# A change to a kernel

A Trainium2 kernel in Tile. Each change is traced through the code before it is run; then its result is given, and at the end why.

## The inputs

From the reference program:

~~~python
D_MODEL = 1024
BATCH = 1
SEQ = 1024
DEPTH = 1
D_INNER = 2 * D_MODEL
D_ATTN = D_INNER // 2
D_SSM = D_INNER - D_ATTN
SB_HEAD_DIM = 64
SB_HEADS = D_ATTN // SB_HEAD_DIM
SSM_HEAD_DIM = 64
SSM_HEADS = D_SSM // SSM_HEAD_DIM
SSM_GROUPS = 2
SSM_STATE = 128
CONV_WIDTH = 4
SSD_CHUNK = 128
Q_BLOCK = 128
NORM_EPS = 1e-6
D_XBC = D_SSM + 2 * SSM_GROUPS * SSM_STATE
D_PROJ = 4 * D_ATTN + D_XBC + SSM_HEADS + D_SSM
DT_MIN = 1e-3
DT_MAX = 1e-1
kernel_name = "hybrid_stickbreak_ssd_layer"
_drawn_inputs = setup_inputs
def setup_inputs(seed: int = 0) -> dict:
    key = jax.random.key(seed)
    ks = jax.random.split(key, 16)
    f = jnp.float32
    nrm = jax.random.normal
    x = nrm(ks[0], (BATCH, SEQ, D_MODEL), f)
    c = nrm(ks[1], (BATCH, D_MODEL), f)
    w_ada = nrm(ks[2], (DEPTH, D_MODEL, 3 * D_MODEL), f) * D_MODEL ** -0.5
    b_ada = 0.02 * nrm(ks[3], (DEPTH, 3 * D_MODEL), f)
    norm_in_gain = 1.0 + 0.1 * nrm(ks[4], (DEPTH, D_MODEL), f)
    w_in = nrm(ks[5], (DEPTH, D_MODEL, D_PROJ), f) * D_MODEL ** -0.5
    conv_w = nrm(ks[6], (DEPTH, CONV_WIDTH, D_XBC), f) * CONV_WIDTH ** -0.5
    conv_b = 0.02 * nrm(ks[7], (DEPTH, D_XBC), f)
    dt0 = jnp.exp(jax.random.uniform(ks[8], (DEPTH, SSM_HEADS), f, math.log(DT_MIN), math.log(DT_MAX)))
    dt_bias = dt0 + jnp.log(-jnp.expm1(-dt0))
    a_log = jnp.log(jax.random.uniform(ks[9], (DEPTH, SSM_HEADS), f, 1.0, 16.0))
    d_skip = 1.0 + 0.1 * nrm(ks[10], (DEPTH, SSM_HEADS), f)
    sb_norm_gain = 1.0 + 0.1 * nrm(ks[11], (DEPTH, D_ATTN), f)
    ssm_norm_gain = 1.0 + 0.1 * nrm(ks[12], (DEPTH, D_SSM), f)
    w_out = nrm(ks[13], (DEPTH, D_INNER, D_MODEL), f) * D_INNER ** -0.5
    norm_f_gain = 1.0 + 0.1 * nrm(ks[14], (D_MODEL,), f)
    return {"x": x, "c": c, "w_ada": w_ada, "b_ada": b_ada, "norm_in_gain": norm_in_gain,
            "w_in": w_in, "conv_w": conv_w, "conv_b": conv_b, "dt_bias": dt_bias,
            "a_log": a_log, "d_skip": d_skip, "sb_norm_gain": sb_norm_gain,
            "ssm_norm_gain": ssm_norm_gain, "w_out": w_out, "norm_f_gain": norm_f_gain}
def setup_inputs(seed=0):
    import zlib
    import numpy as np
    out = dict(_drawn_inputs(seed))
    spreads = {}
    factors = {'conv_b': 7.982, 'd_skip': 4.35}
    for name, (base, spread) in spreads.items():
        noise = np.random.default_rng([zlib.crc32(name.encode()), seed]).standard_normal(out[name].shape)
        drawn = base * np.exp(spread * noise) if base else spread * noise
        out[name] = jnp.asarray(drawn.astype(out[name].dtype))
    for name, factor in factors.items():
        out[name] = (out[name] * factor).astype(out[name].dtype)
    return out
~~~

## The kernel

This version passes the check below.

~~~python
from contextlib import ExitStack
import concourse.bass as bass
import concourse.tile as tile
from concourse import mybir
from concourse.masks import make_identity
from concourse._compat import with_exitstack
F32 = mybir.dt.float32
F32R = mybir.dt.float32r
AF = mybir.ActivationFunctionType
ALU = mybir.AluOpType
AX = mybir.AxisListType
P = 128
S = 1024
D = 1024
KT = 8
TB = 8
HALF = 512
DP = 6672
EPS = 1e-6
C_Q, C_K, C_V, C_Z, C_XBC, C_DT, C_ZS = 0, 1024, 2048, 3072, 4096, 5632, 5648
@with_exitstack
def hybrid_layer_kernel(
    ctx: ExitStack,
    tc: tile.TileContext,
    x: bass.AP,
    c: bass.AP,
    w_ada: bass.AP,
    b_ada: bass.AP,
    norm_in_gain: bass.AP,
    w_in: bass.AP,
    conv_w: bass.AP,
    conv_b: bass.AP,
    dt_bias: bass.AP,
    a_log: bass.AP,
    d_skip: bass.AP,
    sb_norm_gain: bass.AP,
    ssm_norm_gain: bass.AP,
    w_out: bass.AP,
    norm_f_gain: bass.AP,
    out: bass.AP,
):
    nc = tc.nc
    V, A, G, T, SP = nc.vector, nc.scalar, nc.gpsimd, nc.tensor, nc.sync
    pinned = [False]
    def K(ins):
        return tc.keep_in_program_order(ins) if pinned[0] else ins
    cp = ctx.enter_context(tc.tile_pool(name="cp", bufs=1))
    hp = ctx.enter_context(tc.tile_pool(name="hp", bufs=1))
    wp = ctx.enter_context(tc.tile_pool(name="wp", bufs=2))
    sp = ctx.enter_context(tc.tile_pool(name="sp", bufs=2))
    dr = ctx.enter_context(tc.tile_pool(name="dr", bufs=1, space=bass.MemoryType.DRAM))
    pj = ctx.enter_context(tc.tile_pool(name="pj", bufs=2, space=bass.MemoryType.PSUM))
    pz = ctx.enter_context(tc.tile_pool(name="pz", bufs=3, space=bass.MemoryType.PSUM))
    pt = ctx.enter_context(tc.tile_pool(name="pt", bufs=2, space=bass.MemoryType.PSUM))
    pv = ctx.enter_context(tc.tile_pool(name="pv", bufs=1, space=bass.MemoryType.PSUM))
    uid = [0]
    def mk(pool, tag, shape, dtype=F32, bufs=None):
        uid[0] += 1
        kw = {} if bufs is None else {"bufs": bufs}
        return pool.tile(shape, dtype, tag=tag, name=f"{tag}_{uid[0]}", **kw)
    def const(name, shape, dtype=F32):
        return cp.tile(shape, dtype, tag=name, name=name)
    def big(dtype=F32):
        return mk(sp, "big", [P, S], dtype, bufs=8)
    def duo(dtype=F32):
        return mk(sp, "be", [P, 2, S], dtype, bufs=4)
    def bank(pool, tag):
        return mk(pool, tag, [P, HALF])
    rows = mk(sp, "cbm", [P, 2, P], bufs=2)[:, 0, :]
    SP.dma_start(rows[0:8, :], c.rearrange("o (k p) -> (o k) p", p=P))
    SP.dma_start(rows[8:24, :], b_ada[:, 0:2048].rearrange("o (k p) -> (o k) p", p=P))
    SP.dma_start(rows[24:32, :], norm_in_gain.rearrange("o (k p) -> (o k) p", p=P))
    ident = const("ident", [P, P])
    make_identity(nc, ident)
    ones = const("ones", [P, P])
    G.memset(ones, 1.0)
    eps_t = const("eps_t", [P, 2])
    G.memset(eps_t[:, 0:1], EPS)
    G.memset(eps_t[:, 1:2], 4.0 * EPS)
    pr = bank(pv, "pv")
    K(T.transpose(pr[:, :32], rows[0:32, :], ident[0:32, 0:32]))
    cols = const("cols", [P, P])
    V.tensor_copy(cols[:, 0:32], pr[:, :32])
    cact = const("cact", [P, 8])
    A.activation(cact, cols[:, 0:8], AF.Tanh, scale=0.5)
    V.scalar_tensor_tensor(cact, cact, 1.0, cols[:, 0:8], op0=ALU.add, op1=ALU.mult)
    V.tensor_scalar_mul(cact, cact, 0.5)
    def late_consts():
        tri = const("tri", [P, P])
        G.affine_select(out=tri, in_=ones, compare_op=ALU.is_ge, fill=0.0, base=0,
                        pattern=[[1, P]], channel_multiplier=-1)
        tmp4 = mk(sp, "st", [P, 4, P], bufs=2)
        trigt = tmp4[:, 0, :]
        G.affine_select(out=trigt, in_=ones, compare_op=ALU.is_gt, fill=0.0, base=0,
                        pattern=[[-1, P]], channel_multiplier=1)
        rowb = tmp4[:, 1, :]
        G.dma_start(rowb[0:48, :], conv_w.rearrange("o t (k p) -> (o t k) p", p=P))
        G.dma_start(rowb[48:60, :], conv_b.rearrange("o (k p) -> (o k) p", p=P))
        G.dma_start(rowb[60:68, :], sb_norm_gain.rearrange("o (k p) -> (o k) p", p=P))
        G.dma_start(rowb[68:76, :], ssm_norm_gain.rearrange("o (k p) -> (o k) p", p=P))
        dsk = const("dsk", [8, 2])
        G.dma_start(dsk, d_skip.rearrange("o (k e) -> (o k) e", e=2))
        dtb = const("dtb", [P, 16])
        G.dma_start(dtb, dt_bias.broadcast_to([P, 16]))
        alog = const("alog", [P, 16])
        V.tensor_copy(alog[:, 0:1], gsc[:, KT - 1:KT])
        G.dma_start(alog, a_log.broadcast_to([P, 16]))
        dsk_rows = tmp4[0:8, 2, :]
        V.tensor_copy(dsk_rows.rearrange("k (e r) -> k e r", e=2),
                      dsk.unsqueeze(2).broadcast_to([8, 2, 64]))
        pr = bank(pv, "pv")
        K(T.transpose(pr[:, :76], rowb[0:76, :], ident[0:76, 0:76]))
        V.tensor_copy(cols[:, 32:108], pr[:, :76])
        pr = bank(pv, "pv")
        K(T.transpose(pr[:, :8], dsk_rows, ident[0:8, 0:8]))
        dcol = const("dcol", [P, 8])
        V.tensor_copy(dcol, pr[:, :8])
        cw = const("cw", [P, 60])
        V.tensor_scalar_mul(cw, cols[:, 32:92], 0.5)
        aneg = const("aneg", [P, 16])
        A.activation(aneg, alog, AF.Exp)
        V.tensor_scalar_mul(aneg, aneg, -1.0)
        return tri, trigt, tmp4[:, 3, :], dtb, dcol, cw, aneg
    def run(gen):
        for _ in gen:
            pass
    def chain(*gens):
        for g_ in gens:
            yield from g_
    def weave(*parts, until_first=False):
        live = [[g_, tot, 0.0] for g_, tot in parts]
        head = live[0]
        while live if not until_first else head in live:
            it = min(live, key=lambda z: z[2] / z[1])
            try:
                it[2] += next(it[0])
            except StopIteration:
                live.remove(it)
    h_hi, h_lo = [None] * KT, [None] * KT
    def wtile(dtype, tag):
        return mk(wp, tag, [P, 544], dtype, bufs={"raw": 2, "whi": 4, "wlo": 4}[tag])
    def split(raw, n, lo_eng=None):
        hi, lo = wtile(F32R, "whi")[:, :n], wtile(F32R, "wlo")[:, :n]
        if pinned[0]:
            V.tensor_copy(hi, raw[:, :n])
        else:
            A.copy(hi, raw[:, :n])
        (lo_eng or G).tensor_tensor(lo, raw[:, :n], hi.bitcast(F32), op=ALU.subtract)
        return hi, lo
    last_w = [None]
    def load_f(col, tag="raw"):
        halves = []
        for g in range(2):
            raw = wtile(F32, tag)[:, :HALF]
            last_w[0] = SP.dma_start(raw.rearrange("p (k f) -> p k f", f=P),
                                     w_in[0][g * HALF:(g + 1) * HALF, col:col + P]
                                     .rearrange("(k p) f -> p k f", p=P))
            halves.append(raw)
        return halves
    def split_f(halves):
        return [split(raw, HALF) for raw in halves]
    def mm_f(ps, wts, k, b):
        ws = slice(k % 4 * P, (k % 4 + 1) * P)
        whi, wlo = wts[k // 4]
        for n, (w, h) in enumerate(((whi, h_hi[k]), (whi, h_lo[k]), (wlo, h_hi[k]))):
            K(T.matmul(ps, w[:, ws], h[:, b * HALF:(b + 1) * HALF],
                       start=(k == 0 and n == 0), stop=(k == KT - 1 and n == 2)))
    def inproj_f(col, evac):
        wts = split_f(load_f(col))
        for b in range(2):
            ps = bank(pj, "pj")
            for k in range(KT):
                mm_f(ps, wts, k, b)
                yield 0.7
            evac(b, ps)
    def inproj_v(vc, with_dt, v_tiles, dt_raw):
        n = 272 if with_dt else 256
        wts = {}
        for k0 in range(0, KT, 2):
            raw = wtile(F32, "raw")
            rv = raw[:, :2 * n].rearrange("p (k f) -> p k f", f=n)
            rs = slice(k0 * P, (k0 + 2) * P)
            SP.dma_start(rv[:, :, :256], w_in[0][rs, C_V + vc * 256:C_V + (vc + 1) * 256]
                         .rearrange("(k p) f -> p k f", p=P))
            if with_dt:
                SP.dma_start(rv[:, :, 256:272], w_in[0][rs, C_DT:C_DT + 16]
                             .rearrange("(k p) f -> p k f", p=P))
            whi, wlo = split(raw, 2 * n)
            for k in range(2):
                wts[k0 + k] = (whi, wlo, slice(k * n, (k + 1) * n))
        for i in range(TB):
            ps = bank(pj, "pj")
            ts_ = slice(i * P, (i + 1) * P)
            for k in range(KT):
                whi, wlo, ws = wts[k]
                K(T.matmul(ps[:, :n], h_hi[k][:, ts_], whi[:, ws], start=(k == 0), stop=False))
                K(T.matmul(ps[:, :n], h_hi[k][:, ts_], wlo[:, ws], start=False, stop=False))
                K(T.matmul(ps[:, :n], h_lo[k][:, ts_], whi[:, ws], start=False, stop=(k == KT - 1)))
                if k == 3:
                    yield 1.4
            for j in range(2):
                A.copy(v_tiles[j][:, i * P:(i + 1) * P], ps[:, j * P:(j + 1) * P])
            if with_dt:
                V.tensor_tensor(dt_raw[:, i, :], ps[:, 256:272], dtb, op=ALU.add)
            yield 1.4
    def v_alloc():
        return [mk(sp, "v", [P, S], bufs=3) for _ in range(2)]
    xt = [None] * TB
    ssq = const("ssq", [P, TB])
    rstd = const("rstd", [P, TB])
    shc = const("shc", [P, 8])
    gsc = const("gsc", [P, 8])
    ind = const("ind", [P, 1])
    V.tensor_reduce(ind, ident.rearrange("p (q r) -> p q r", r=32)[:, :, 0], axis=AX.X, op=ALU.add)
    cact32 = mk(sp, "st", [P, KT, 32], bufs=2)
    V.tensor_copy(cact32, cact.unsqueeze(2).broadcast_to([P, KT, 32]))
    def load_x(i):
        xt[i] = big()
        SP.dma_start(xt[i], x[0, i * P:(i + 1) * P, :])
    def load_ada(k):
        pair = []
        for s in range(2):
            n = 2 * k + s
            if n == 15:
                aw = duo()[:, 0].rearrange("p (k s f) -> p k s f", s=2, f=P)
            elif n < 8:
                tag = f"h{'hl'[s]}{7 - k}"
                aw = hp.tile([P, 4, 2, P], F32, tag=tag, name=f"aw{n}")
            else:
                tag, bufs = (("bc", 4), ("v", 3), ("bc", 4), ("v", 3), ("bc", 4), ("v", 3),
                             ("bc", 4))[n - 8]
                aw = mk(sp, tag, [P, 4, 2, P], bufs=bufs)
            for e in range(2):
                SP.dma_start(aw[:, :, e, :],
                             w_ada[0][4 * s * P:4 * (s + 1) * P, e * D + k * P:e * D + (k + 1) * P]
                             .rearrange("(k p) f -> p k f", p=P))
            pair.append(aw)
        return pair
    aws = [None] * KT
    first = []
    aws[0] = load_ada(0)
    for i in range(4):
        load_x(i)
    for col, tag in ((10, "raw"), (8, "wlo")):
        first.append(load_f(C_XBC + col * P, tag))
    for k in (1, 2):
        aws[k] = load_ada(k)
    for i in range(4, TB):
        load_x(i)
    for k in range(3, KT):
        aws[k] = load_ada(k)
    def norm_x(i):
        junk = mk(sp, "om", [P, 1028], bufs=2)
        A.activation(junk[:, :S], xt[i], AF.Square, accum_out=ssq[:, i:i + 1])
        A.activation(rstd[:, i:i + 1], ssq[:, i:i + 1], AF.Sqrt, scale=1.0 / D, bias=eps_t[:, 0:1])
        V.reciprocal(rstd[:, i:i + 1], rstd[:, i:i + 1])
        V.tensor_scalar_mul(xt[i], xt[i], rstd[:, i:i + 1])
    def ada_cols(k):
        pa = bank(pv, "pv") if k % 2 == 0 else bank(pz, "pz")
        for kk in range(KT):
            q = kk % 4
            K(T.matmul(pa[32 * q:32 * q + 32, 0:256], cact32[:, kk, :],
                     aws[k][kk // 4][:, q].rearrange("p s f -> p (s f)"),
                     start=(kk < 4), stop=(kk >= 4)))
        rws = mk(sp, "cbm", [P, 2, P], bufs=2)
        V.tensor_copy(rws.rearrange("p s f -> p (s f)"), pa[:, 0:256])
        for s in range(2):
            K(T.matmul(pa[:, 256 + s:257 + s], rws[:, s, :], ind, start=True, stop=True))
        V.tensor_tensor(shc[:, k:k + 1], pa[:, 256:257], cols[:, 8 + k:9 + k], op=ALU.add)
        V.tensor_tensor(gsc[:, k:k + 1], pa[:, 257:258], cols[:, 16 + k:17 + k], op=ALU.add)
        V.tensor_scalar(gsc[:, k:k + 1], gsc[:, k:k + 1], 1.0, cols[:, 24 + k:25 + k],
                        op0=ALU.add, op1=ALU.mult)
    hfs = duo()
    n_mod = [0]
    def modulate(k, hb):
        if hb == 0:
            h_hi[k] = hp.tile([P, S], F32R, tag=f"hh{k}", name=f"hh{k}")
            h_lo[k] = hp.tile([P, S], F32R, tag=f"hl{k}", name=f"hl{k}")
        ptt = bank(pt, "pt")
        for q in range(4):
            i = hb * 4 + q
            K(T.transpose(ptt[:, q * P:(q + 1) * P], xt[i][:, k * P:(k + 1) * P], ident))
        sl = slice(hb * HALF, (hb + 1) * HALF)
        n_mod[0] += 1
        hf = hfs[:, n_mod[0] // 2 % 2, n_mod[0] % 2 * HALF:(n_mod[0] % 2 + 1) * HALF]
        A.activation(hf, ptt, AF.Identity, scale=gsc[:, k:k + 1], bias=shc[:, k:k + 1])
        V.tensor_copy(h_hi[k][:, sl], hf)
        (G if hb else V).tensor_tensor(h_lo[k][:, sl], hf, h_hi[k][:, sl].bitcast(F32), op=ALU.subtract)
    def mm_h(k, hb):
        ws = slice(k * P, (k + 1) * P)
        sl = slice(hb * HALF, (hb + 1) * HALF)
        for n, (w, h) in enumerate(((0, h_hi[k]), (1, h_hi[k]), (0, h_lo[k]))):
            for ps, wt in ((ps_c, first[0]), (ps_b, first[1])):
                K(T.matmul(ps[hb], wt[w][:, ws], h[:, sl],
                         start=(k == 0 and n == 0), stop=(k == KT - 1 and n == 2)))
    WARM = 24
    ps_c = [bank(pj, "pj"), bank(pj, "pj")]
    ps_b = [bank(pz, "pz"), bank(pz, "pz")]
    ada_cols(0)
    for i in range(4):
        norm_x(i)
    wlos = duo(F32R)
    for n in range(2):
        whi, wlo = mk(sp, "sq", [P, S], F32R, bufs=2), wlos[:, n]
        for g, raw in enumerate(first[n]):
            sl = slice(g * HALF, (g + 1) * HALF)
            V.tensor_copy(whi[:, sl], raw)
            (V if n else G).tensor_tensor(wlo[:, sl], raw, whi[:, sl].bitcast(F32), op=ALU.subtract)
        first[n] = (whi, wlo)
    modulate(0, 0)
    for n in range(WARM):
        K(T.matmul(ps_b[1][:, :P], xt[0][:, :P], ones, start=True, stop=True))
    ada_cols(1)
    modulate(1, 0)
    mm_h(0, 0)
    ada_cols(2)
    modulate(2, 0)
    mm_h(1, 0)
    for i in range(4, TB):
        norm_x(i)
    modulate(0, 1)
    ada_cols(3)
    mm_h(2, 0)
    modulate(1, 1)
    mm_h(0, 1)
    modulate(2, 1)
    mm_h(1, 1)
    for k in range(3, KT):
        modulate(k, 0)
        modulate(k, 1)
        if k + 1 < KT:
            ada_cols(k + 1)
        if k == 3:
            mm_h(2, 1)
        else:
            mm_h(k - 1, 0)
            mm_h(k - 1, 1)
    mm_h(KT - 1, 0)
    mm_h(KT - 1, 1)
    tri, trigt, acT, dtb, dcol, cw, aneg = late_consts()
    def conv_in(u, b, ps):
        A.copy(u[:, 3 + b * HALF:3 + (b + 1) * HALF], ps)
    def conv_buf():
        u = mk(sp, "om", [P, 1028], bufs=2)
        G.memset(u[:, 0:3], 0.0)
        return u
    def conv_post(j, u, dst):
        V.tensor_scalar(dst, u[:, 3:3 + S], cw[:, 36 + j:37 + j], cw[:, 48 + j:49 + j],
                        op0=ALU.mult, op1=ALU.add)
        for tap in range(2, -1, -1):
            V.scalar_tensor_tensor(dst, u[:, tap:tap + S], cw[:, 12 * tap + j:12 * tap + j + 1],
                                   dst, op0=ALU.mult, op1=ALU.add)
        th = mk(sp, "th", [P, S], bufs=1)
        A.activation(th, dst, AF.Tanh)
        V.scalar_tensor_tensor(dst, th, 1.0, dst, op0=ALU.add, op1=ALU.mult)
    def conv_tile(j, dst):
        box = []
        def evac(b, ps):
            if b == 0:
                box.append(conv_buf())
            conv_in(box[0], b, ps)
        yield from inproj_f(C_XBC + j * P, evac)
        conv_post(j, box[0], dst)
    u_d = dr.tile([KT, P, S], F32, tag="u_d", name="u_d")
    y_d = dr.tile([KT, P, S], F32, tag="y_d", name="y_d")
    sq_s = mk(sp, "sq", [P, S], bufs=2)
    xs = [None] * 8
    Cg, Bg = [None, None], [None, None]
    Cg[0] = mk(sp, "bc", [P, S], bufs=4)
    Bg[0] = mk(sp, "bc", [P, S], bufs=4)
    for j, ps, dst in ((10, ps_c, Cg[0]), (8, ps_b, Bg[0])):
        u = conv_buf()
        for b in range(2):
            conv_in(u, b, ps[b])
        conv_post(j, u, dst)
    v_cur = v_alloc()
    tmp3 = mk(sp, "st", [P, 4, P], bufs=2)
    dt_raw = tmp3[:, 3, :].rearrange("p (i h) -> p i h", h=16)
    run(inproj_v(0, True, v_cur, dt_raw))
    def xs_tiles(js):
        for j in js:
            xs[j] = big()
            yield from conv_tile(j, xs[j])
    def bc_tiles(g):
        Cg[g] = mk(sp, "bc", [P, S], bufs=4)
        yield from conv_tile(10 + g, Cg[g])
        Bg[g] = mk(sp, "bc", [P, S], bufs=4)
        yield from conv_tile(8 + g, Bg[g])
    dt_f = dt_raw.rearrange("p i h -> p (i h)")
    ex = tmp3[:, 0, :]
    V.scalar_tensor_tensor(ex, dt_f, -1.0, dt_f, op0=ALU.mult, op1=ALU.min)
    A.activation(ex, ex, AF.Exp)
    den = tmp3[:, 1, :]
    V.tensor_scalar_add(den, ex, 2.0)
    V.reciprocal(den, den)
    V.tensor_tensor(ex, ex, den, op=ALU.mult)
    usq = den
    V.tensor_tensor(usq, ex, ex, op=ALU.mult)
    ser = tmp3[:, 2, :]
    NT = 10
    V.tensor_scalar(ser, usq, 1.0 / (2 * NT + 1), 1.0 / (2 * NT - 1), op0=ALU.mult, op1=ALU.add)
    for n in range(NT - 2, -1, -1):
        V.tensor_tensor(ser, ser, usq, op=ALU.mult)
        V.tensor_scalar_add(ser, ser, 1.0 / (2 * n + 1))
    V.tensor_tensor(ser, ser, ex, op=ALU.mult)
    dt_t = const("dt_t", [P, TB, 16])
    dt_tf = dt_t.rearrange("p i h -> p (i h)")
    V.tensor_scalar(dt_tf, dt_f, 0.0, None, op0=ALU.max)
    V.scalar_tensor_tensor(dt_tf, ser, 2.0, dt_tf, op0=ALU.mult, op1=ALU.add)
    ld = tmp3[:, 1, :].rearrange("p (i h) -> p i h", h=16)
    ldf = ld.rearrange("p i h -> p (i h)")
    V.tensor_tensor(ld, dt_t, aneg.unsqueeze(1).broadcast_to([P, TB, 16]), op=ALU.mult)
    pr = bank(pt, "pt")
    K(T.matmul(pr[:, 0:P], tri, ldf, start=True, stop=True))
    K(T.matmul(pr[:, P:2 * P], trigt, ldf, start=True, stop=True))
    K(T.matmul(pr[:, 2 * P:3 * P], ldf, tri, start=True, stop=True))
    acum = const("acum", [P, TB, 16])
    V.tensor_copy(acum.rearrange("p i h -> p (i h)"), pr[:, 0:P])
    dte = const("dte", [P, TB, 16])
    A.activation(dte.rearrange("p i h -> p (i h)"), pr[:, P:2 * P], AF.Exp)
    V.tensor_copy(acT, pr[:, 2 * P:3 * P])
    acT_d = dr.tile([P, P], F32, tag="acT_d", name="acT_d")
    A.dma_start(acT_d, acT)
    run(xs_tiles(range(0, 4)))
    def ssd_group(g):
        Ct, Bt = Cg[g], Bg[g]
        st = None
        hs = slice(8 * g, 8 * g + 8)
        for ch in range(TB):
            ts_ = slice(ch * P, (ch + 1) * P)
            am = duo().rearrange("p u (h t) -> p u h t", t=P)
            abc, m = am[:, 0], am[:, 1]
            r0 = ch * 16 + 8 * g
            A.dma_start(abc, acT_d[r0:r0 + 8, :].unsqueeze(0).broadcast_to([P, 8, P]))
            for h in range(8):
                V.tensor_scalar(m[:, h, :], abc[:, h, :], acum[:, ch, 8 * g + h:8 * g + h + 1], 0.0,
                                op0=ALU.subtract, op1=ALU.min)
            A.activation(m, m, AF.Exp)
            A.activation(abc, abc, AF.Exp)
            cd = mk(sp, "cdy", [P, 8], bufs=2)
            V.tensor_copy(cd, abc[:, :, P - 1])
            pc = bank(pt, "pt")
            K(T.matmul(pc[:, 0:P], Bt[:, ts_], Ct[:, ts_], start=True, stop=True))
            K(T.transpose(pc[:, P:2 * P], Bt[:, ts_], ident))
            cbm = mk(sp, "cbm", [P, 2, P], bufs=2)
            V.tensor_tensor(cbm[:, 0, :], pc[:, 0:P], tri, op=ALU.mult)
            V.tensor_copy(cbm[:, 1, :], pc[:, P:2 * P])
            V.tensor_tensor(m, m, cbm[:, 0:1, :].broadcast_to([P, 8, P]), op=ALU.mult)
            px = bank(pt, "pt")
            for j in range(4):
                K(T.transpose(px[:, j * P:(j + 1) * P], xs[4 * g + j][:, ts_], ident))
            xd = mk(sp, "sq" if ch % 2 else "v", [P, 2, 8, 64], bufs=2 if ch % 2 else 3)
            V.tensor_tensor(xd[:, 0], px.rearrange("p (h r) -> p h r", r=64),
                            dt_t[:, ch, hs].unsqueeze(2).broadcast_to([P, 8, 64]), op=ALU.mult)
            py = bank(pz, "pz")
            if ch > 0:
                G.tensor_tensor(abc, abc, Ct[:, ts_].unsqueeze(1).broadcast_to([P, 8, P]), op=ALU.mult)
            for j in range(4):
                for e in range(2):
                    h = 2 * j + e
                    po = py[64 * e:64 * e + 64, j * P:(j + 1) * P]
                    K(T.matmul(po, xd[:, 0, h, :], m[:, h, :], start=True, stop=(ch == 0)))
                if ch > 0:
                    for e in range(2):
                        h = 2 * j + e
                        po = py[64 * e:64 * e + 64, j * P:(j + 1) * P]
                        K(T.matmul(po, st[:, h, :], abc[:, h, :], start=False, stop=True))
            for j in range(4):
                jj = 4 * g + j
                V.scalar_tensor_tensor(xs[jj][:, ts_], xs[jj][:, ts_], dcol[:, jj:jj + 1],
                                       py[:, j * P:(j + 1) * P], op0=ALU.mult, op1=ALU.add)
            if ch < TB - 1:
                G.tensor_tensor(xd[:, 1], xd[:, 0],
                                dte[:, ch, hs].unsqueeze(2).broadcast_to([P, 8, 64]), op=ALU.mult)
                pst = bank(pv, "pv")
                K(T.matmul(pst, cbm[:, 1, :], xd[:, 1].rearrange("p h r -> p (h r)"), start=True, stop=True))
                nst = mk(sp, "st", [P, 8, 64], bufs=2)
                psv = pst.rearrange("p (h r) -> p h r", r=64)
                if ch == 0:
                    V.tensor_copy(nst, psv)
                else:
                    V.tensor_tensor(nst, st, cd.unsqueeze(2).broadcast_to([P, 8, 64]), op=ALU.mult)
                    V.tensor_tensor(nst, nst, psv, op=ALU.add)
                st = nst
            yield 3.4
    def gate_ssm(j):
        box = []
        def evac(b, ps):
            if b == 0:
                box.append(mk(sp, "th", [P, S], bufs=1))
            th, sl = box[0], slice(b * HALF, (b + 1) * HALF)
            A.activation(th[:, sl], ps, AF.Tanh, scale=0.5)
            V.scalar_tensor_tensor(th[:, sl], th[:, sl], 1.0, ps, op0=ALU.add, op1=ALU.mult)
            V.tensor_tensor(xs[j][:, sl], xs[j][:, sl], th[:, sl], op=ALU.mult)
        yield from inproj_f(C_ZS + j * P, evac)
        if j == 0:
            A.activation(sq_s, xs[j], AF.Square)
        else:
            sq = mk(sp, "om", [P, 1028], bufs=2)
            A.activation(sq[:, :S], xs[j], AF.Square)
            G.tensor_tensor(sq_s, sq_s, sq[:, :S], op=ALU.add)
        G.tensor_tensor(xs[j], xs[j], cols[:, 100 + j:101 + j].broadcast_to([P, S]), op=ALU.mult)
        SP.dma_start(u_d[j], xs[j])
    def row_rstd(sq, eps_i, name):
        pr_ = bank(pt, "pt")
        for i in range(TB):
            K(T.matmul(pr_[:, i:i + 1], sq[:, i * P:(i + 1) * P], ones[:, 0:1], start=True, stop=True))
        r = const(name, [P, TB])
        A.activation(r, pr_[:, 0:TB], AF.Sqrt, scale=1.0 / D, bias=eps_t[:, eps_i:eps_i + 1])
        V.reciprocal(r, r)
        return r
    sq_a_box = []
    def chunks(w):
        if w <= 512:
            return [(0, max(w, 256))]
        if w == 640:
            return [(0, 384), (384, 256)]
        return [(0, 512), (512, w - 512)] if w != 768 else [(0, 512), (512, 256)]
    def qk(p, box):
        parts = []
        def evac(b, ps):
            if b == 0:
                parts.extend((big(F32R), big(F32R)))
            hi, lo = parts[-2:]
            sl = slice(b * HALF, (b + 1) * HALF)
            A.copy(hi[:, sl], ps)
            V.tensor_tensor(lo[:, sl], ps, hi[:, sl].bitcast(F32), op=ALU.subtract)
        for base in (C_Q, C_K):
            yield from inproj_f(base + p * P, evac)
        box[p] = parts
    zgs = {}
    def zgate_evac(p):
        def evac(b, ps):
            if b == 0:
                zgs[p] = mk(sp, "bc", [P, S], bufs=4)
            zg = zgs[p][:, b * HALF:(b + 1) * HALF]
            A.activation(zg, ps, AF.Tanh, scale=0.5)
            V.scalar_tensor_tensor(zg, zg, 1.0, ps, op0=ALU.add, op1=ALU.mult)
            V.tensor_scalar(zg, zg, cols[:, 92 + p:93 + p], 0.5, op0=ALU.mult, op1=ALU.mult)
        return evac
    def zgate(p):
        yield from inproj_f(C_Z + p * P, zgate_evac(p))
    LAG = 2
    BLOCKS = (7, 6, 5, 4, 3, 2, 1, 0)
    def attn_all(box, vs, need):
        tiles, pav = {}, {}
        steps = [(p, i) for p in range(8) for i in BLOCKS]
        def scores(p, i):
            need(p)
            qh, ql, kh, kl = box[p]
            u, W = i % 2, (i + 1) * P
            if u == 1:
                tiles[p, i // 2] = [duo(), duo()]
            tl = tiles[p, i // 2]
            oms = [mk(sp, "om", [P, 1028], bufs=2), mk(sp, "bc", [P, S], bufs=4)]
            for e in range(2):
                G.memset(tl[e][:, u, W - 1:W], 0.0)
            for (c0, cw_) in chunks(W):
                zs = [bank(pz, "pz") for _ in range(2)]
                for n, (a, k_) in enumerate(((qh, kh), (qh, kl), (ql, kh))):
                    for e in range(2):
                        r = slice(64 * e, 64 * e + 64)
                        K(T.matmul(zs[e][:, :cw_], a[r, i * P:(i + 1) * P], k_[r, c0:c0 + cw_],
                                 start=(n == 0), stop=(n == 2)))
                use = min(cw_, W - c0)
                last = c0 + use == W
                for e in range(2):
                    A.activation(oms[e][:, c0:c0 + use], zs[e][:, :use], AF.Sigmoid, scale=-0.125)
                    A.activation(tl[e][:, u, c0:c0 + use - last], zs[e][:, :use - last], AF.Sigmoid, scale=0.125)
                yield p, {512: 2.0, 384: 1.7, 256: 1.3}[cw_]
            for e in range(2):
                be, om = tl[e][:, u], oms[e]
                diag, rest = om[:, W - P:W][:, ::-1], om[:, 0:W - P][:, ::-1]
                V.tensor_tensor_scan(diag, diag, ident[:, ::-1], 0.0, op0=ALU.mult, op1=ALU.max)
                if i:
                    V.tensor_tensor_scan(rest, rest, rest, om[:, W - P:W - P + 1], op0=ALU.mult, op1=ALU.bypass)
                V.tensor_tensor(be[:, :W - 1], be[:, :W - 1], om[:, 1:W], op=ALU.mult)
        def turned(p, i):
            for e in range(2):
                be = tiles[p, i // 2][e][:, i % 2]
                for j0 in range(0, i + 1, 4):
                    j1 = min(i + 1, j0 + 4)
                    ptt = bank(pt, "pt")
                    for j in range(j0, j1):
                        K(T.transpose(ptt[:, (j - j0) * P:(j - j0 + 1) * P], be[:, j * P:(j + 1) * P], ident))
                    A.copy(be[:, j0 * P:j1 * P], ptt[:, :(j1 - j0) * P])
                yield p, 2.0 if e == 1 and i % 2 == 0 else 0.7
        def values(p, i0):
            tl, hb, q0 = tiles.pop((p, i0 // 2)), i0 // 4, i0 % 4
            if q0 == 2:
                pav[p] = bank(pv, "pv")
            for j in range(i0 + 2):
                u = int(j > i0)
                for e in range(2):
                    K(T.matmul(pav[p][64 * e:64 * e + 64, (q0 + u) * P:(q0 + 2) * P],
                             vs[p][:, j * P + 64 * e:j * P + 64 * e + 64],
                             tl[e][:, u:2, j * P:(j + 1) * P], start=(j == 0), stop=(j > i0)))
                if j % 4 == 3:
                    yield p, 0.3
            if q0 == 2:
                return
            sl = slice(hb * HALF, (hb + 1) * HALF)
            if p == 0 and hb == 1:
                sq_a_box.append(mk(sp, "sq", [P, S], bufs=2))
            sq_a = sq_a_box[0]
            if p == 0:
                A.activation(sq_a[:, sl], pav[p], AF.Square)
            else:
                sq = mk(sp, "th", [P, S], bufs=1)
                A.activation(sq[:, sl], pav[p], AF.Square)
                G.tensor_tensor(sq_a[:, sl], sq_a[:, sl], sq[:, sl], op=ALU.add)
            V.tensor_tensor(zgs[p][:, sl], pav[p], zgs[p][:, sl], op=ALU.mult)
            if hb == 0:
                SP.dma_start(y_d[p], zgs[p])
        for g in range(len(steps) + LAG):
            if g < len(steps):
                yield from scores(*steps[g])
            if g >= LAG:
                p, i = steps[g - LAG]
                yield from turned(p, i)
                if i % 2 == 0:
                    yield from values(p, i)
    row = {}
    def gate_sum():
        gate_b = row["sum"] = mk(sp, "sq", [P, S], bufs=2)
        for k in range(KT):
            for g in range(2):
                gw = wtile(F32, "raw")[:, :HALF]
                sl = slice(g * HALF, (g + 1) * HALF)
                SP.dma_start(gw, w_ada[0][k * P:(k + 1) * P, 2048 + g * HALF:2048 + (g + 1) * HALF])
                if k == 0:
                    V.tensor_scalar_mul(gate_b[:, sl], gw, cact[:, 0:1])
                else:
                    V.scalar_tensor_tensor(gate_b[:, sl], gw, cact[:, k:k + 1], gate_b[:, sl],
                                           op0=ALU.mult, op1=ALU.add)
            yield 0.05
    def gate_row():
        gate_b = row["sum"]
        for b in range(2):
            sl = slice(b * HALF, (b + 1) * HALF)
            gw = wtile(F32, "raw")[:, :HALF]
            SP.dma_start(gw[0:1, :], b_ada[:, 2048 + b * HALF:2048 + (b + 1) * HALF])
            V.tensor_tensor(gate_b[0:1, sl], gate_b[0:1, sl], gw[0:1, :], op=ALU.add)
            pg = bank(pj, "pj")
            K(T.matmul(pg, ones, gate_b[:, sl], start=True, stop=True))
            V.tensor_copy(gate_b[:, sl], pg)
        yield 1.7
        row["gate"] = gate_b
    def load_wout(base, hi_t, lo_t, k, tag):
        for g in range(2):
            raw = wtile(F32, tag)[:, :HALF]
            sl = slice(g * HALF, (g + 1) * HALF)
            with tc.issue_after(last_w[0].ins):
                SP.dma_start(raw, w_out[0][base + k * P:base + (k + 1) * P, sl])
            A.copy(hi_t[k][:, sl], raw)
            (G if k % 2 else V).tensor_tensor(lo_t[k][:, sl], raw, hi_t[k][:, sl].bitcast(F32), op=ALU.subtract)
    WT = ("raw", "whi", "wlo") * 3
    AT = ("raw",) * 8
    def slot(tag):
        return mk(sp, tag, [P, S], bufs={"big": 8, "v": 3, "bc": 4}[tag])
    def load_y(src, i, tag, mark):
        yr = slot(tag)
        V.tensor_copy(yr[:, 0:1], mark)
        SP.dma_start(yr.rearrange("p (k t) -> p k t", t=P), src[:, :, i * P:(i + 1) * P].rearrange("k p t -> p k t"))
        return [split(yr[:, g * HALF:(g + 1) * HALF], HALF, V) for g in range(2)]
    def outproj(yt, w_h, w_l, evac):
        for b in range(2):
            ps = bank(pj, "pj")
            sl = slice(b * HALF, (b + 1) * HALF)
            for k in range(KT):
                yh, yl = yt[k // 4]
                ks = slice(k % 4 * P, (k % 4 + 1) * P)
                for n, (y, w) in enumerate(((yh, w_h[k]), (yh, w_l[k]), (yl, w_h[k]))):
                    K(T.matmul(ps, y[:, ks], w[:, sl], start=(k == 0 and n == 0), stop=(k == KT - 1 and n == 2)))
                yield 0.7
            evac(sl, ps)
    t2_d = dr.tile([TB, P, D], F32, tag="t2_d", name="t2_d")
    marks = {n: const(f"mark{n}", [P, 1]) for n in (0, 4, 6)}
    YT = ("v",) + ("big",) * 5 + ("bc",) * 2
    XT = ("big",) * 3 + ("bc",) * 5
    wo_h, wo_l = [None] * KT, [None] * KT
    def turn():
        wts = split_f(load_f(C_Z + 7 * P))
        V.tensor_copy(marks[0], wts[1][0][:, 0:1].bitcast(F32))
        for b in range(2):
            ps = bank(pj, "pj")
            for k in range(KT):
                mm_f(ps, wts, k, b)
                if b:
                    wo_h[k] = hp.tile([P, S], F32R, tag=f"hh{k}", name=f"woh{k}")
                    wo_l[k] = hp.tile([P, S], F32R, tag=f"hl{k}", name=f"wol{k}")
                    load_wout(1024, wo_h, wo_l, k, WT[k])
                yield 0.7
            zgate_evac(7)(b, ps)
    def out_ssm():
        for i in range(TB):
            with tc.issue_after(last_w[0].ins):
                yt = load_y(u_d, i, YT[i], marks[0])
            t3 = slot("v") if i < 7 else mk(sp, "th", [P, S], bufs=1)
            def evac(sl, ps):
                V.scalar_tensor_tensor(t3[:, sl], ps, rstds["s"][:, i:i + 1], row["gate"][:, sl],
                                       op0=ALU.mult, op1=ALU.mult)
            yield from outproj(yt, wo_h, wo_l, evac)
            t2 = slot(XT[i])
            V.tensor_copy(t2[:, 0:1], marks[0])
            with tc.issue_after(last_w[0].ins):
                SP.dma_start(t2, x[0, i * P:(i + 1) * P, :])
            if i in (4, 6):
                V.tensor_copy(marks[i], t3[:, 0:1])
                row[i] = True
            G.tensor_tensor(t2, t2, t3, op=ALU.add)
            SP.dma_start(t2_d[i], t2)
    T6 = 28.0
    TT = 40.0
    weave((ssd_group(0), 27.0), (chain(bc_tiles(1), xs_tiles(range(4, 8))), 62.0))
    box, vs = {}, {0: v_cur[0], 1: v_cur[1]}
    weave((ssd_group(1), 27.0), (chain(*[gate_ssm(j) for j in range(4)], qk(0, box)), 63.0))
    pinned[0] = True
    rstds = {}
    def v_next(p):
        tl = v_alloc()
        vs[p], vs[p + 1] = tl
        yield from inproj_v(p // 2, False, tl, None)
    def rows_s():
        rstds["s"] = row_rstd(sq_s, 1, "r_s")
        yield 0.9
    sides = [(chain(zgate(0), *[gate_ssm(j) for j in range(4, 8)], qk(1, box)), 78.4),
             (chain(zgate(1), qk(2, box), rows_s(), v_next(2)), 56.9),
             (chain(zgate(2), qk(3, box), zgate(3)), 44.8),
             (chain(qk(4, box), v_next(4)), 44.8),
             (chain(zgate(4), qk(5, box), zgate(5)), 44.8),
             (chain(gate_sum(), qk(6, box), v_next(6)), 45.2),
             (chain(zgate(6), gate_row(), qk(7, box), turn()), 46.5),
             (out_ssm(), TT)]
    def side_all():
        for p, (gen, tot) in enumerate(sides):
            for cost in gen:
                yield p, cost / tot
    side = side_all()
    done = [0.0]
    def side_step():
        p, share = next(side)
        done[0] = max(done[0], p) + share
    def need(p):
        while p not in box:
            side_step()
    PER_PAIR = 5 * 2.0 + 3 * 1.7 + 4 * 1.3 + 12 * 0.7 + 4 * 2.0 + 4 * 0.3
    LEAD = 0.1
    upto = LEAD
    for p, share in attn_all(box, vs, need):
        upto += share / PER_PAIR
        while done[0] < upto:
            side_step()
    tail = side
    while 6 not in row:
        next(tail)
    r_a = row_rstd(sq_a_box[0], 0, "r_a")
    gf_b = mk(sp, "v", [P, S], bufs=3)
    V.tensor_copy(gf_b[:, 0:1], r_a[:, 0:1])
    SP.dma_start(gf_b, norm_f_gain.unsqueeze(0).broadcast_to([P, D]))
    wa = [mk(sp, "big", [P, S], F32R, bufs=8) for _ in range(8)]
    for w_ in wa:
        V.tensor_copy(w_[:, 1:2], marks[4])
    for n in range(4):
        w_ = duo(F32R)
        wa += [w_[:, 0], w_[:, 1]]
        V.tensor_copy(w_[:, :, 0:1], r_a[:, 0:2].unsqueeze(2))
    wa_h, wa_l = wa[0::2], wa[1::2]
    for k in range(KT):
        load_wout(0, wa_h, wa_l, k, AT[k])
    run(tail)
    fs = const("fs", [P, TB])
    for i in range(TB):
        yt = load_y(y_d, i, "bc", marks[6])
        t2 = mk(sp, "om", [P, 1028], bufs=2)[:, :S]
        V.tensor_copy(t2[:, 0:1], r_a[:, i:i + 1])
        SP.dma_start(t2, t2_d[i])
        r = mk(sp, "v", [P, S], bufs=3)
        sq = mk(sp, "th", [P, S], bufs=1)
        fi = fs[:, i:i + 1]
        if i < TB - 1:
            def evac(sl, ps):
                V.scalar_tensor_tensor(r[:, sl], ps, r_a[:, i:i + 1], row["gate"][:, sl],
                                       op0=ALU.mult, op1=ALU.mult)
            run(outproj(yt, wa_h, wa_l, evac))
            V.tensor_tensor(r, r, t2, op=ALU.add)
            A.activation(sq, r, AF.Square, accum_out=fi)
            A.activation(fi, fi, AF.Sqrt, scale=1.0 / D, bias=eps_t[:, 0:1])
            V.reciprocal(fi, fi)
            V.scalar_tensor_tensor(r, r, fi, gf_b, op0=ALU.mult, op1=ALU.mult)
            SP.dma_start(out[0, i * P:(i + 1) * P, :], r)
            continue
        part = const("part", [P, 3])
        cuts = ((0, 512), (512, 768), (768, 1024))
        for n, (c0, c1) in enumerate(cuts):
            ps = bank(pj, "pj")
            for k in range(KT):
                yh, yl = yt[k // 4]
                ks = slice(k % 4 * P, (k % 4 + 1) * P)
                for m, (y, w) in enumerate(((yh, wa_h[k]), (yh, wa_l[k]), (yl, wa_h[k]))):
                    K(T.matmul(ps[:, :c1 - c0], y[:, ks], w[:, c0:c1],
                             start=(k == 0 and m == 0), stop=(k == KT - 1 and m == 2)))
            sl = slice(c0, c1)
            V.scalar_tensor_tensor(r[:, sl], ps[:, :c1 - c0], r_a[:, i:i + 1], row["gate"][:, sl],
                                   op0=ALU.mult, op1=ALU.mult)
            V.tensor_tensor(r[:, sl], r[:, sl], t2[:, sl], op=ALU.add)
            A.activation(sq[:, sl], r[:, sl], AF.Square, accum_out=part[:, n:n + 1])
            if n == 0:
                V.tensor_tensor(r[:, sl], r[:, sl], gf_b[:, sl], op=ALU.mult)
            if n == 1:
                V.tensor_tensor(part[:, 0:1], part[:, 0:1], part[:, 1:2], op=ALU.add)
        V.tensor_tensor(fi, part[:, 0:1], part[:, 2:3], op=ALU.add)
        A.activation(fi, fi, AF.Sqrt, scale=1.0 / D, bias=eps_t[:, 0:1])
        V.reciprocal(fi, fi)
        A.activation(r[:, :HALF], r[:, :HALF], AF.Copy, scale=fi)
        V.scalar_tensor_tensor(r[:, HALF:], r[:, HALF:], fi, gf_b[:, HALF:], op0=ALU.mult, op1=ALU.mult)
        for b in range(2):
            sl = slice(b * HALF, (b + 1) * HALF)
            SP.dma_start(out[0, i * P:(i + 1) * P, sl], r[:, sl])
_INS = ["x", "c", "w_ada", "b_ada", "norm_in_gain", "w_in", "conv_w", "conv_b", "dt_bias", "a_log",
        "d_skip", "sb_norm_gain", "ssm_norm_gain", "w_out", "norm_f_gain"]
_OUTS = [((1, S, D), "float32")]
def kernel(**inputs):
    import numpy as _np
    import concourse.bacc as _bacc
    import concourse.tile as _tile
    from concourse import mybir as _mybir
    from concourse.bass_utils import run_bass_kernel_spmd as _run
    nc = _bacc.Bacc("TRN2", target_bir_lowering=False, num_devices=1)
    arrays, args = {}, []
    for name in _INS:
        a = _np.ascontiguousarray(inputs[name])
        arrays[f"in_{name}_dram"] = a
        args.append(nc.dram_tensor(f"in_{name}_dram", a.shape, _mybir.dt.from_np(a.dtype), kind="ExternalInput").ap())
    for i, (shape, dtype) in enumerate(_OUTS):
        dt = _mybir.dt.from_np(_np.dtype(dtype))
        args.append(nc.dram_tensor(f"out_{i}_dram", shape, dt, kind="ExternalOutput").ap())
    with _tile.TileContext(nc, schedule_with_timeline_sim=True) as tc:
        hybrid_layer_kernel(tc, *args)
    r = _run(nc, [arrays], core_ids=[0])
    got = tuple(r.results[0][f"out_{i}_dram"] for i in range(len(_OUTS)))
    return got[0]
~~~

## The check

Each version is built for the chip and then run in the instruction-level simulator with its race detector on. The run must end, and the outputs must be finite and agree with the reference within bounds. A version can fail by a data race, a semaphore race, a deadlock, NaN or inf, wrong values, a read of memory that it has not written, or a refusal by the build. The simulator fills memory that was never written with NaN and refuses most reads of bytes that still belong to an earlier tile. Tile gives a tile its slot at its first write; tiles of one tag take their slots in the order in which the code first writes them, while other ready work may be reordered; a deadlock over slots is found when the kernel is built. The race detector takes semaphore waits and drains, with what follows from them, as order. Queue order serves between TensorE's matmuls and transposes, except in the row-tile case below; on another engine it does not order a compute instruction's write after an earlier compute instruction's read, whatever the distance. It also counts as data races, when nothing orders them, two engines on one PSUM bank and 32-partition quadrant, reads included; two matmuls from different row tiles of one tiling mode into one bank and quadrant; and two Pool instructions in which different Q7 cores both read or both write the same 16 partitions, the cores being counted from each operand's start partition. A wait on an engine's compute instruction covers its earlier compute instructions. Most reads of SBUF or PSUM bytes last written under another tensor's name are refused, padding included.

## Change 1, to the kernel above

~~~diff
--- before.py
+++ after.py
@@ -50,8 +50,8 @@
     sp = ctx.enter_context(tc.tile_pool(name="sp", bufs=2))
     dr = ctx.enter_context(tc.tile_pool(name="dr", bufs=1, space=bass.MemoryType.DRAM))
     pj = ctx.enter_context(tc.tile_pool(name="pj", bufs=2, space=bass.MemoryType.PSUM))
-    pz = ctx.enter_context(tc.tile_pool(name="pz", bufs=3, space=bass.MemoryType.PSUM))
-    pt = ctx.enter_context(tc.tile_pool(name="pt", bufs=2, space=bass.MemoryType.PSUM))
+    pz = ctx.enter_context(tc.tile_pool(name="pz", bufs=4, space=bass.MemoryType.PSUM))
+    pt = ctx.enter_context(tc.tile_pool(name="pt", bufs=1, space=bass.MemoryType.PSUM))
     pv = ctx.enter_context(tc.tile_pool(name="pv", bufs=1, space=bass.MemoryType.PSUM))
     uid = [0]
     def mk(pool, tag, shape, dtype=F32, bufs=None):
@@ -276,7 +276,7 @@
         if hb == 0:
             h_hi[k] = hp.tile([P, S], F32R, tag=f"hh{k}", name=f"hh{k}")
             h_lo[k] = hp.tile([P, S], F32R, tag=f"hl{k}", name=f"hl{k}")
-        ptt = bank(pt, "pt")
+        ptt = bank(pt, "pt") if n_mod[0] % 2 else bank(pz, "pz")
         for q in range(4):
             i = hb * 4 + q
             K(T.transpose(ptt[:, q * P:(q + 1) * P], xt[i][:, k * P:(k + 1) * P], ident))
@@ -446,7 +446,7 @@
             V.tensor_tensor(cbm[:, 0, :], pc[:, 0:P], tri, op=ALU.mult)
             V.tensor_copy(cbm[:, 1, :], pc[:, P:2 * P])
             V.tensor_tensor(m, m, cbm[:, 0:1, :].broadcast_to([P, 8, P]), op=ALU.mult)
-            px = bank(pt, "pt")
+            px = bank(pz, "pz")
             for j in range(4):
                 K(T.transpose(px[:, j * P:(j + 1) * P], xs[4 * g + j][:, ts_], ident))
             xd = mk(sp, "sq" if ch % 2 else "v", [P, 2, 8, 64], bufs=2 if ch % 2 else 3)
@@ -540,41 +540,53 @@
         return evac
     def zgate(p):
         yield from inproj_f(C_Z + p * P, zgate_evac(p))
-    LAG = 2
-    BLOCKS = (7, 6, 5, 4, 3, 2, 1, 0)
+    GROUPS = {7: ((7, 0, 512), (7, 512, 512)), 6: ((6, 0, 512), (6, 512, 384)),
+              5: ((5, 0, 384), (5, 384, 256)), 4: ((4, 0, 384), (4, 384, 256)),
+              3: ((3, 0, 512), (2, 0, 384)), 1: ((1, 0, 256), (0, 0, 128))}
+    ROUND = (("v", 2, -1), ("s", 7, 0), ("t", 1, -1), ("t", 0, -1), ("s", 6, 0), ("v", 0, -1), ("s", 5, 0),
+             ("t", 7, 0), ("s", 4, 0), ("t", 6, 0), ("v", 6, 0), ("s", 3, 0), ("t", 5, 0), ("t", 4, 0),
+             ("v", 4, 0), ("s", 1, 0), ("t", 3, 0), ("t", 2, 0))
     def attn_all(box, vs, need):
         tiles, pav = {}, {}
-        steps = [(p, i) for p in range(8) for i in BLOCKS]
-        def scores(p, i):
+        def scores(p, g):
             need(p)
             qh, ql, kh, kl = box[p]
-            u, W = i % 2, (i + 1) * P
-            if u == 1:
-                tiles[p, i // 2] = [duo(), duo()]
-            tl = tiles[p, i // 2]
+            for i in {i for i, _, _ in GROUPS[g]}:
+                if i % 2 == 1:
+                    tiles[p, i // 2] = [duo(), duo()]
             oms = [mk(sp, "om", [P, 1028], bufs=2), mk(sp, "bc", [P, S], bufs=4)]
-            for e in range(2):
-                G.memset(tl[e][:, u, W - 1:W], 0.0)
-            for (c0, cw_) in chunks(W):
+            parts = []
+            for i, c0, cw_ in GROUPS[g]:
                 zs = [bank(pz, "pz") for _ in range(2)]
+                mw = max(cw_, 256)
                 for n, (a, k_) in enumerate(((qh, kh), (qh, kl), (ql, kh))):
                     for e in range(2):
                         r = slice(64 * e, 64 * e + 64)
-                        K(T.matmul(zs[e][:, :cw_], a[r, i * P:(i + 1) * P], k_[r, c0:c0 + cw_],
-                                 start=(n == 0), stop=(n == 2)))
-                use = min(cw_, W - c0)
-                last = c0 + use == W
+                        K(T.matmul(zs[e][:, :mw], a[r, i * P:(i + 1) * P], k_[r, c0:c0 + mw],
+                                   start=(n == 0), stop=(n == 2)))
+                parts.append((i, c0, cw_, zs))
+            at = {}
+            for i, c0, cw_, zs in parts:
+                W = (i + 1) * P
+                at.setdefault(i, 0 if i == g else 512)
+                last = c0 + cw_ == W
                 for e in range(2):
-                    A.activation(oms[e][:, c0:c0 + use], zs[e][:, :use], AF.Sigmoid, scale=-0.125)
-                    A.activation(tl[e][:, u, c0:c0 + use - last], zs[e][:, :use - last], AF.Sigmoid, scale=0.125)
-                yield p, {512: 2.0, 384: 1.7, 256: 1.3}[cw_]
-            for e in range(2):
-                be, om = tl[e][:, u], oms[e]
-                diag, rest = om[:, W - P:W][:, ::-1], om[:, 0:W - P][:, ::-1]
-                V.tensor_tensor_scan(diag, diag, ident[:, ::-1], 0.0, op0=ALU.mult, op1=ALU.max)
-                if i:
-                    V.tensor_tensor_scan(rest, rest, rest, om[:, W - P:W - P + 1], op0=ALU.mult, op1=ALU.bypass)
-                V.tensor_tensor(be[:, :W - 1], be[:, :W - 1], om[:, 1:W], op=ALU.mult)
+                    be, om = tiles[p, i // 2][e][:, i % 2], oms[e][:, at[i] + c0:at[i] + c0 + cw_]
+                    if c0 == 0:
+                        V.memset(be[:, W - 1:W], 0.0)
+                    A.activation(om, zs[e][:, :cw_], AF.Sigmoid, scale=-0.125)
+                    A.activation(be[:, c0:c0 + cw_ - last], zs[e][:, :cw_ - last], AF.Sigmoid, scale=0.125)
+            for i in at:
+                W = (i + 1) * P
+                for e in range(2):
+                    be, om = tiles[p, i // 2][e][:, i % 2], oms[e][:, at[i]:at[i] + W]
+                    diag, rest = om[:, W - P:W][:, ::-1], om[:, 0:W - P][:, ::-1]
+                    V.tensor_tensor_scan(diag, diag, ident[:, ::-1], 0.0, op0=ALU.mult, op1=ALU.max)
+                    if i:
+                        V.tensor_tensor_scan(rest, rest, rest, om[:, W - P:W - P + 1],
+                                             op0=ALU.mult, op1=ALU.bypass)
+                    V.tensor_tensor(be[:, :W - 1], be[:, :W - 1], om[:, 1:W], op=ALU.mult)
+            yield 2.0
         def turned(p, i):
             for e in range(2):
                 be = tiles[p, i // 2][e][:, i % 2]
@@ -584,7 +596,7 @@
                     for j in range(j0, j1):
                         K(T.transpose(ptt[:, (j - j0) * P:(j - j0 + 1) * P], be[:, j * P:(j + 1) * P], ident))
                     A.copy(be[:, j0 * P:j1 * P], ptt[:, :(j1 - j0) * P])
-                yield p, 2.0 if e == 1 and i % 2 == 0 else 0.7
+                    yield 1.0 + 0.2 * (j1 - j0)
         def values(p, i0):
             tl, hb, q0 = tiles.pop((p, i0 // 2)), i0 // 4, i0 % 4
             if q0 == 2:
@@ -595,8 +607,6 @@
                     K(T.matmul(pav[p][64 * e:64 * e + 64, (q0 + u) * P:(q0 + 2) * P],
                              vs[p][:, j * P + 64 * e:j * P + 64 * e + 64],
                              tl[e][:, u:2, j * P:(j + 1) * P], start=(j == 0), stop=(j > i0)))
-                if j % 4 == 3:
-                    yield p, 0.3
             if q0 == 2:
                 return
             sl = slice(hb * HALF, (hb + 1) * HALF)
@@ -612,18 +622,20 @@
             V.tensor_tensor(zgs[p][:, sl], pav[p], zgs[p][:, sl], op=ALU.mult)
             if hb == 0:
                 SP.dma_start(y_d[p], zgs[p])
-        for g in range(len(steps) + LAG):
-            if g < len(steps):
-                yield from scores(*steps[g])
-            if g >= LAG:
-                p, i = steps[g - LAG]
-                yield from turned(p, i)
-                if i % 2 == 0:
-                    yield from values(p, i)
+        for p in range(9):
+            for what, i, before in ROUND:
+                if not 0 <= p + before < 8:
+                    continue
+                if what == "v":
+                    values(p + before, i)
+                else:
+                    yield from (scores if what == "s" else turned)(p + before, i)
     row = {}
-    def gate_sum():
-        gate_b = row["sum"] = mk(sp, "sq", [P, S], bufs=2)
-        for k in range(KT):
+    def gate_sum(k0, k1):
+        if k0 == 0:
+            row["sum"] = mk(sp, "sq", [P, S], bufs=2)
+        gate_b = row["sum"]
+        for k in range(k0, k1):
             for g in range(2):
                 gw = wtile(F32, "raw")[:, :HALF]
                 sl = slice(g * HALF, (g + 1) * HALF)
@@ -652,8 +664,8 @@
             sl = slice(g * HALF, (g + 1) * HALF)
             with tc.issue_after(last_w[0].ins):
                 SP.dma_start(raw, w_out[0][base + k * P:base + (k + 1) * P, sl])
-            A.copy(hi_t[k][:, sl], raw)
-            (G if k % 2 else V).tensor_tensor(lo_t[k][:, sl], raw, hi_t[k][:, sl].bitcast(F32), op=ALU.subtract)
+            G.tensor_copy(hi_t[k][:, sl], raw)
+            V.tensor_tensor(lo_t[k][:, sl], raw, hi_t[k][:, sl].bitcast(F32), op=ALU.subtract)
     WT = ("raw", "whi", "wlo") * 3
     AT = ("raw",) * 8
     def slot(tag):
@@ -726,11 +738,11 @@
         yield 0.9
     sides = [(chain(zgate(0), *[gate_ssm(j) for j in range(4, 8)], qk(1, box)), 78.4),
              (chain(zgate(1), qk(2, box), rows_s(), v_next(2)), 56.9),
-             (chain(zgate(2), qk(3, box), zgate(3)), 44.8),
+             (chain(zgate(2), gate_sum(0, 4), qk(3, box), gate_sum(4, 8), zgate(3)), 45.2),
              (chain(qk(4, box), v_next(4)), 44.8),
-             (chain(zgate(4), qk(5, box), zgate(5)), 44.8),
-             (chain(gate_sum(), qk(6, box), v_next(6)), 45.2),
-             (chain(zgate(6), gate_row(), qk(7, box), turn()), 46.5),
+             (chain(zgate(4), gate_row(), qk(5, box), zgate(5)), 46.5),
+             (chain(qk(6, box), v_next(6)), 44.8),
+             (chain(zgate(6), qk(7, box), turn()), 44.8),
              (out_ssm(), TT)]
     def side_all():
         for p, (gen, tot) in enumerate(sides):
@@ -744,10 +756,10 @@
     def need(p):
         while p not in box:
             side_step()
-    PER_PAIR = 5 * 2.0 + 3 * 1.7 + 4 * 1.3 + 12 * 0.7 + 4 * 2.0 + 4 * 0.3
+    PER_PAIR = 6 * 2.0 + 24 * 1.0 + 72 * 0.2
     LEAD = 0.1
     upto = LEAD
-    for p, share in attn_all(box, vs, need):
+    for share in attn_all(box, vs, need):
         upto += share / PER_PAIR
         while done[0] < upto:
             side_step()
~~~

### Trace

1. The diff, hunk by hunk.
- Pools: `pz` goes from 3 to 4 banks, `pt` from 2 to 1.
- `modulate`: `ptt` comes from `pz` when `n_mod[0]` is even, else from `pt`.
- `ssd_group`: `px` moves from `pt` to `pz`.
- `attn_all`: `BLOCKS` and `LAG` give way to `GROUPS` and `ROUND`. `scores(p, g)` fills up to four `pz` banks, then one `om` tile and one `bc` tile. The last-column memset moves from Pool to Vector.
- `turned` yields per bank, and `values` loses its yields.
- The driver loop becomes nine rounds.
- `gate_sum(k0, k1)` is split in two.
- `load_wout`: `hi` is copied on Pool, `lo` always subtracted on Vector.
- `sides` and `PER_PAIR` are rebalanced.

2. PSUM space. `pj` 2, `pz` 4, `pt` 1, `pv` 1 make 8 banks, the 8 that the Trainium skill's PSUM page gives per partition. It fits.

3. Can `modulate` starve on `pz`? `ps_b` holds two banks through the whole phase, so two rotate. `ada_cols` with odd k takes one and evacuates it into `rws`, `shc` and `gsc`. Even calls of `modulate` take one and release it at the `A.activation(hf, ptt, ...)`. Each user's reader precedes the next tile's first write in the code. No cycle.

4. `ssd_group` takes `px` then `py` from `pz`. `px` is freed by the `xd[:, 0]` multiply, `py` by the four `scalar_tensor_tensor`. `pc` alone uses `pt`, evacuated into `cbm`. Closed.

5. Generator forms. With its yields gone, `values` is a plain function, and the driver calls it plainly with `values(p + before, i)`. `scores` and `turned` still yield and are driven by `yield from`. Yields are now bare numbers and the outer loop unpacks only `share`. `turned` covers 12 banks per head half, 24 in all, with 72 transposed blocks, so 24 + 14.4 + 12 equals `PER_PAIR`.

6. Do the four `be` slots suffice for `ROUND`? Each `tiles` entry takes two. Round p: `v 2,-1` pops (p-1, 1), `s 7` makes (p, 3), `v 0,-1` pops (p-1, 0), `s 5` makes (p, 2), `v 6` pops (p, 3), `s 3` makes (p, 1), `v 4` pops (p, 2), `s 1` makes (p, 0). At most two pairs are live. Round 0 skips the -1 entries and round 8 runs only those. Closed.

7. Does the later `values(p, 0)` hold `v` slots too long? Round 1 reaches `v 0,-1` after 9.2 of 50.4, at `upto` about 1.18. `v_next(2)` starts after 34.5 of 56.9, at about 1.61. `v_next(4)` and `v_next(6)` start at 3.5 and 5.5, against releases at 3.18 and 5.18. `qk(p + 2)` starts after round p has issued `scores(p, 1)`, so the eight `big` slots rotate as well.

8. `sq` has two slots. `sq_s` is last read in `rows_s()` of side 1, `sq_a` is first written in round 0, and the sum is first written in side 2. `gate_row` in side 4 follows both halves of `gate_sum`. The side totals agree: 11.2 + 0.2 + 22.4 + 0.2 + 11.2 = 45.2, and 11.2 + 1.7 + 22.4 + 11.2 = 46.5. Closed.

9. `bc` slots. At worst `zgs[p-1]`, `zgs[p]`, `zgs[p+1]` and one `oms[1]` are live: four of four. The `oms[1]` tiles succeed each other through their own scans and product, so progress remains.

10. `load_wout`. `G.tensor_copy` moves SBUF to SBUF, and no PSUM operand reaches Pool. All operands start at partition 0, so each Q7 core keeps its own 16 partitions, as the Trainium skill's GPSIMD page describes for ordinary compute. The subtract on Vector waits across engines through the tile dependency. Whether Pool rounds to float32r exactly as Scalar does is not stated in the Trainium skill; that would touch precision only.

11. `scores`, first trip, g = 7. Parts (7, 0, 512) and (7, 512, 512): four banks of 512 columns. W = 1024, `at[7]` = 0. `om` is written over 0..1023 and `be` over 0..1022, plus column 1023 by the memset. The scans read 896..1023 and 0..895. All written.

12. g = 6: 512 + 384 = 896 = 7 × 128. Covered. g = 4: 384 + 256 = 640 = 5 × 128. Covered. g = 3: i = 3 has 512 at offset 0, and i = 2 has 384 at offset 512, ending at 896 inside both 1028 and 1024. g = 1: i = 1 has 256; i = 0 has 128 at offset 512, with `mw` = 256 read from `k_[r, 0:256]`. Covered.

13. g = 5: the entry is `5: ((5, 0, 384), (5, 384, 256))`. W = 6 × 128 = 768, yet 384 + 256 = 640. The old `chunks(768)` gave 512 + 256. Does anything else write columns 640..767? For part 0, `om` is columns 0..383. For part 1, `last = c0 + cw_ == W` is 640 == 768, false, so `om` is 384..639 and `be` is 384..639. The memset writes only `be[:, 767:768]`. No matmul covers keys 640..767.

14. The reader follows. With W = 768 and `at[5]` = 0, `om` spans 0..767 and `diag` is `om[:, 640:768][:, ::-1]`. `V.tensor_tensor_scan(diag, diag, ident[:, ::-1], ...)` reads all 128 of those columns. `oms` was made fresh in this call by `mk(sp, "om", ...)` and `mk(sp, "bc", ...)`, so no earlier group's values belong to it. The slot's bytes there were last written under an older tile's name: `om` by the g = 7 score tile, `bc` by an earlier tile. The product `be[:, :W - 1]` would likewise read `be` columns 640..766, never written in this tile. Nothing closes this; it happens on every schedule, first at p = 0.

15. Weighing. Pools, tags and side timing close, and no unordered pair appeared. The certain fault is the 128 diagonal columns of block 5, read by the scan with no writer under that tile's name. The read is forecast to be refused before any output value can be compared. NaN or wrong values would come only if the read were allowed.

Verdict before the run: it reads memory that it has not written, or goes out of bounds (chance of passing: 2 in 100).

### Result

The version read memory that it had not written, or went out of bounds.

~~~text
RuntimeError: Attempt to read data for sbuf tensor om_447_3189 (id: 354) accessed memory that's potentially conflicting with
  - om_417_3022 (line 60, id: 335)
~~~

## Trying a fix

Steps 13 and 14 found this fault. om_447_3189 (id 354) is likely the om tile of g = 5. Its unwritten columns 640..767 still belong to om_417_3022 (id 335), likely g = 7, two groups earlier in a tag of two slots. The repair must cover all 768 columns.

~~~diff
--- before.py
+++ after.py
@@ -542,5 +542,5 @@
         yield from inproj_f(C_Z + p * P, zgate_evac(p))
     GROUPS = {7: ((7, 0, 512), (7, 512, 512)), 6: ((6, 0, 512), (6, 512, 384)),
-              5: ((5, 0, 384), (5, 384, 256)), 4: ((4, 0, 384), (4, 384, 256)),
+              5: ((5, 0, 512), (5, 512, 256)), 4: ((4, 0, 384), (4, 384, 256)),
               3: ((3, 0, 512), (2, 0, 384)), 1: ((1, 0, 256), (0, 0, 128))}
     ROUND = (("v", 2, -1), ("s", 7, 0), ("t", 1, -1), ("t", 0, -1), ("s", 6, 0), ("v", 0, -1), ("s", 5, 0),
~~~

With 512 + 256 = 768, both om tiles are full before the scans, and be gets columns 0..766 from the activations and 767 from the memset. The other groups already sum to their widths. Each part stays within one bank and the group still takes four pz banks, so no space is added. The remaining risk is a fault in later rounds that the early stop hid, such as in the float32r copies on Pool. Chance of passing: 82 in 100.

The patched version passed the check.

The run confirms that widths of 512 + 256 for block 5 suffice; the patched version was not run on a chip. The patch cures the fault: every column the scans read now has a writer in its own group. It gives up no part of the change and no overlap, and adds no wait. The other entries already sum to their widths, so no second place needs mending. Which groups own the two named tiles was rightly left as likely.

## Why change 1 failed

The deciding rule comes from the stated check: most reads of bytes last written under another tile's name are refused, this scan's among them. Before the change, `chunks(W)` derived the split from `W` itself, and `last = c0 + use == W` came true on the final piece, so every column that the scans read was filled.

By the code a chip would be harmed too (not run). Block 5's scores for its diagonal keys are never computed, and the scan and product would use stale data.

The trace in hindsight. The forecast was right. Steps 13 and 14 decided it, and they hold. One closed step is false in its number. Step 9 says "`zgs[p-1]`, `zgs[p]`, `zgs[p+1]` and one `oms[1]` are live: four of four". By program order at most two `zgs` are live: `zgate(3)` begins at 2 + 34/45.2, about 2.75, after `values(1, 0)` at about 2.18, and `zgate(4)` evacuates while at most `zgs[3]` remains. The pass of the patched version, which shares those lines, settles for the check the doubts about slots, banks and Pool's `hi` copy.

To carry over. When computed chunk lists are replaced by a hand-written table, add up each entry's widths and compare with the extent that the later scan or product reads.
